# A change to a kernel

A Trainium2 kernel in raw Bass. Each change is traced through the code before it is run; then its result is given, and at the end why.

## The inputs

From the reference program:

~~~python
D_MODEL = 1024
BATCH = 1
SEQ = 1024
DEPTH = 1
HYENA_WIDTH = D_MODEL // 2
ATTN_WIDTH = D_MODEL - HYENA_WIDTH
ATTN_HEAD_DIM = 64
ATTN_HEADS = ATTN_WIDTH // (2 * ATTN_HEAD_DIM)
IN_WIDTH = 3 * HYENA_WIDTH + 3 * ATTN_WIDTH
FILTER_EMB_DIM = 33
FILTER_ORDER = 64
FILTER_TARGET = 1e-2
FILTER_FAST_DECAY_PCT = 0.3
FILTER_SLOW_DECAY_PCT = 1.5
D_FF = 4 * D_MODEL
ROPE_THETA = 10000.0
Q_BLOCK = 128
NORM_EPS = 1e-6
SUBLN_EPS = 1e-5
F32 = jnp.float32
_first_inputs = first_inputs
_narrow_inputs = first_inputs
BRANCH_WIDTH = D_MODEL // 4
N_BRANCHES = 3
SB_HEADS = 4
SB_HEAD_DIM = BRANCH_WIDTH // SB_HEADS
SB_BLOCK = 128
HGRN_HEADS = 4
HGRN_HEAD_DIM = BRANCH_WIDTH // HGRN_HEADS
HGRN_EXP_CLIP = 60.0
GLA_HEADS = 4
GLA_VALUE_DIM = BRANCH_WIDTH // GLA_HEADS
GLA_KEY_DIM = GLA_VALUE_DIM // 2
GLA_KEY_WIDTH = GLA_HEADS * GLA_KEY_DIM
GLA_GATE_RANK = 16
GLA_TAU = 16.0
CHUNK = 64
NORM_EPS_2 = 1e-5
DEEPNORM_ALPHA = (2 * DEPTH) ** 0.25
HEAD_DIM = 64
def setup_inputs(seed=0):
    out = dict(first_inputs(seed))
    for name, value in second_inputs(seed + 1).items():
        if name != "x":
            out[name + "_2"] = value
    for name, value in third_inputs(seed + 2).items():
        if name != "x":
            out[name + "_3"] = value
    return out
def setup_inputs(seed=0):
    import zlib
    import numpy as np
    out = dict(_drawn_inputs(seed))
    spreads = {}
    factors = {'lam_k2': 8.0, 'gla_gate_b_2': 5.481}
    for name, (base, spread) in spreads.items():
        noise = np.random.default_rng([zlib.crc32(name.encode()), seed]).standard_normal(out[name].shape)
        drawn = base * np.exp(spread * noise) if base else spread * noise
        out[name] = jnp.asarray(drawn.astype(out[name].dtype))
    for name, factor in factors.items():
        out[name] = (out[name] * factor).astype(out[name].dtype)
    return out
~~~

## The kernel

This version passes the check below. Parts that the changes do not touch are left out, as marked.

~~~python
import math
from contextlib import ExitStack
import numpy as np
import concourse.bass as bass
from concourse import mybir
P = 128
T = 1024
HT = 512
D = 1024
KD = D // P
F32 = mybir.dt.float32
ALU = mybir.AluOpType
ACT = mybir.ActivationFunctionType
AX = mybir.AxisListType
class Stage:
# ... lines 16 to 28 left out
    def sem(self, name):
        self.sems.append(self.nc.alloc_semaphore(f"{self.name}_{name}"))
        return self.sems[-1]
class Chain:
    def __init__(self, eng, sem):
        self.eng, self.sem, self.done, self.base, self.n = eng, sem, 0, 0, 0
    def step(self, ins):
        self.n += 1
        ins.then_inc(self.sem, 1)
        self.eng.wait_ge(self.sem, self.base + self.n)
    def loop(self, i, per):
        self.base, self.n = self.done + i * per, 0
    def looped(self, times, per):
        assert self.n == per, (self.n, per)
        self.done += times * per
        self.base, self.n = self.done, 0
# ... lines 45 to 55 left out
def project(nc, name, act, KT, w, J, KC, dst=None, out=None, epilogue="copy",
            norm=None, feed=None, also=None):
# ... lines 58 to 60 left out
    with Stage(nc, name) as r:
        W = [r.sb(f"w{s}", [P, KC * P + extra]) for s in range(2)]
# ... lines 63 to 75 left out
        own = r.sem("dve_own")
# ... lines 77 to 80 left out
        if norm is not None:
# ... lines 82 to 85 left out
            gained, sq_ready, sq_used, var_ready, rstd_ready, act_own = (
# ... lines 87 to 103 left out
        with nc.Block() as block:
# ... lines 105 to 152 left out
            def _(dve):
# ... lines 154 to 164 left out
                def take(i, u):
                    dve.wait_ge(chunks, (i * 2 + u + 1) * NCH + 2)
                    if epilogue == "copy" and out is not None:
                        dve.wait_ge(ev_free[u], i * 16 + 16)
                        if norm is None:
                            ins = nc.vector.tensor_copy(ev[u][:, :], acc[u][:, :])
                        else:
                            ins = nc.vector.tensor_tensor(ev[u][:, :], acc[u][:, :], rstd[:, :], ALU.mult)
# ... lines 173 to 248 left out
def normalise(nc, name, src, dst, ones, gain, eps, add_to=None, beta=None):
    with Stage(nc, name) as r:
# ... lines 251 to 257 left out
        own, act_own = r.sem("dve_own"), r.sem("act_own")
# ... lines 259 to 311 left out
def head_norm(nc, name, src, dsts, heads_ones, width, gain, eps, scale=1.0, gate=None, gate_kind=None,
# ... lines 313 to 315 left out
    with Stage(nc, name) as r:
        X, G, A = ([r.sb(f"{n}{s}", [P, T]) for s in range(3)] for n in "xga")
# ... lines 318 to 330 left out
        with nc.Block() as block:
# ... lines 332 to 382 left out
            def _(dve):
                ch = Chain(dve, own)
                for j in range(N):
                    ins = nc.vector.tensor_scalar(scaled_gain[:, j:j + 1], gain[j], scales[j], None, ALU.mult)
# ... lines 387 to 395 left out
                def finish(j):
# ... lines 397 to 402 left out
                    ins = nc.vector.scalar_tensor_tensor(x, x, scaled_gain[:, j:j + 1], rstd[j % 2][:, :],
                                                         ALU.mult, ALU.mult)
                    if beta is not None:
                        ch.step(ins)
                        ins = nc.vector.tensor_scalar(x, x, beta[j], None, ALU.add)
# ... lines 408 to 436 left out
HW = 512
HC = HW // P
FO = 64
# ... lines 440 to 450 left out
    jobs = [("norm", 0)]
# ... lines 452 to 454 left out
def first_projection(nc, xT, gain, ones, ident, w, attn_rows, taps, x0_rows, g_rows, g_nat, zT, w1, w2, w3, w4, cols,
                     decay, sum_f, dif_f):
    jobs = first_jobs()
    ring_order = [job for job in jobs if job[0] != "tile"]
    ring_no = {job: n for n, job in enumerate(ring_order)}
    with Stage(nc, "first") as r:
# ... lines 461 to 463 left out
        W = [r.sb(f"w{s}", [P, KD * P]) for s in range(2)]
        ev = [r.sb(f"ev{s}", [P, T]) for s in range(2)]
        raw, x1 = r.sb("raw", [P, T]), r.sb("x1", [P, T])
# ... lines 467 to 470 left out
        C, dec, bw = r.sb("cols", [FO, 4]), r.sb("dec", [P, KD, HW]), r.sb("bw", [P, HW])
        acc = [r.ps(f"acc{s}", [P, T]) for s in range(2)]
        ring = [r.ps(f"ring{s}", [P, KD, P]) for s in range(2)]
# ... lines 474 to 481 left out
        made = r.sem("ring_made")
        freed = [r.sem(f"ring_freed{s}") for s in range(2)]
        arg_ready, h_ready, own, act_own = (r.sem(n) for n in ("arg_ready", "h_ready", "dve_own", "act_own"))
        def flat(job):
            return ring[ring_no[job] % 2][:, :, :].rearrange("p c t -> p (c t)")
        def await_made(eng, job):
            eng.wait_ge(made, ring_no[job] + 1)
        with nc.Block() as block:
# ... lines 490 to 502 left out
            def _(pe):
                for job in jobs:
# ... lines 505 to 544 left out
                    else:
                        pe.wait_ge(g_ready, m + 1)
                        by_parity = g[m % 2][:, :].rearrange("p (m e) -> p e m", e=2)
# ... lines 548 to 552 left out
            def _(act):
# ... lines 554 to 560 left out
                for job in jobs:
# ... lines 562 to 565 left out
                    elif what == "turn":
                        await_made(act, job)
                        nc.scalar.activation(g_nat[:, :, m * P:(m + 1) * P], ring[ring_no[job] % 2][:, :, :], ACT.Copy)\
                          .then_inc(freed[ring_no[job] % 2], 1)
            @block.vector
            def _(dve):
                ch = Chain(dve, own)
# ... lines 573 to 576 left out
                nc.vector.tensor_scalar(sq[0][:, :], flat(("norm", 0)), 1.0 / D, EPS, ALU.mult, ALU.add)\
# ... lines 578 to 580 left out
                dve.sem_inc(freed[0], 1)
                def convolve(dst, a, c):
                    t = taps_sb[:, a * HC + c, :]
                    ch.step(nc.vector.tensor_scalar(dst[:, :], raw[:, :], t[:, 1:2], t[:, 3:4], ALU.mult, ALU.add))
                    ch.step(nc.vector.scalar_tensor_tensor(dst[:, 1:T], raw[:, 0:T - 1], t[:, 0:1], dst[:, 1:T],
                                                           ALU.mult, ALU.add))
                    return nc.vector.scalar_tensor_tensor(dst[:, 0:T - 1], raw[:, 1:T], t[:, 2:3], dst[:, 0:T - 1],
                                                          ALU.mult, ALU.add)
                for job in jobs:
                    what, m = job
                    if what == "tile":
                        dve.wait_ge(tile_done, m + 1)
                        if m < 12:
                            c, a = divmod(m, 3)
                            if m == 0:
                                dve.wait_ge(params_in, 16 * 8)
                            ch.step(nc.vector.tensor_tensor(raw[:, :], acc[m % 2][:, :], rstd[:, :], ALU.mult))
# ... lines 598 to 605 left out
                            else:
                                if c >= 2:
                                    dve.wait_ge(g_sent[c % 2], 16 * (c // 2))
                                    dve.wait_ge(made, ring_no[("turn", c - 2)] + 1)
# ... lines 610 to 620 left out
                    elif what == "layer":
                        await_made(dve, job)
                        a, q = arg[:, :], turns[:, :]
                        ch.step(nc.vector.tensor_scalar(a, flat(job)[0:FO, :], C[:, m:m + 1], C[:, 3:4], ALU.add, ALU.mult))
                        dve.sem_inc(freed[ring_no[job] % 2], 1)
# ... lines 626 to 631 left out
                    elif what == "filters":
                        await_made(dve, job)
# ... lines 634 to 636 left out
                        dve.sem_inc(freed[ring_no[job] % 2], 1)
                        ch.step(nc.vector.tensor_tensor(dif_f[:, m, :], sum_f[:, m, :], bw[:, :], ALU.subtract))
                        ch.step(nc.vector.tensor_tensor(sum_f[:, m, :], sum_f[:, m, :], bw[:, :], ALU.add))
            @block.gpsimd
            def _(pool):
                for m in range(24):
                    if m < 12:
                        c, a = divmod(m, 3)
# ... lines 645 to 650 left out
                    else:
                        pool.wait_ge(ev_ready, m - 11)
                        pool.dma_start(attn_rows[m - 12], ev[m % 2][:, :]).then_inc(ev_sent[m % 2], 16)
                for s in range(2):
                    pool.wait_ge(x0_sent[s], 16 * 2)
# ... lines 656 to 715 stand in the diff
    with Stage(nc, "ca") as r:
        SP = r.sb("spec", [P, 2 * KD, HW])
        W = [r.sb(f"w{s}", [P, 4, FT * P]) for s in range(2)]
        raw = [r.sb(f"raw{s}", [P, HW]) for s in range(2)]
        SG, FL, tmp = r.sb("signal", [P, 2, 2, HW]), r.sb("filter", [P, 2, 2, HW]), r.sb("tmp", [P, 4, HW])
        Q, K_ = ([r.sb(f"{n}{s}", [P, T]) for s in range(2)] for n in "qk")
        Xr, C, S_ = r.sb("xr", [P, T]), r.sb("cos", [P, T]), r.sb("sin", [P, T])
        VT = r.sb("vt", [P, T])
        V = [r.sb(f"v{s}", [P, KD, P]) for s in range(2)]
        Pr = [[r.sb(f"p{c}{s}", [P, T]) for s in range(2)] for c in range(2)]
        PT = r.sb("pt", [P, KD, P])
        Y = [r.sb(f"y{s}", [P, T]) for s in range(2)]
        sq, rstd, fix = r.sb("sq", [P, T]), r.sb("rstd", [P, T]), r.sb("fix", [P, T])
        st = r.sb("st", [P, 2, 8])
        bcol, scaled_gain, neg_lam = r.sb("bias", [P, HC]), r.sb("gain", [P, 4]), r.sb("neg_lam", [P, 1])
# ... lines 731 to 733 left out
        ring = [r.ps(f"ring{s}", [P, HT]) for s in range(2)]
        inverse = (sum_f, dif_f)
        xg = [w[:, :, :].rearrange("p a c -> p (a c)") for w in W]
        t1 = tmp[:, :, :].rearrange("p a c -> p (a c)")[:, 0:T]
        conv_out = [x[:, :, :, :].rearrange("p a b c -> p (a b c)")[:, 0:T] for x in (SG, FL)]
        once_in = r.sem("once_in")
        w_in, xg_in = ([r.sem(f"{n}_in{s}") for s in range(2)] for n in ("w", "xg"))
        inv_in = [r.sem(f"inv_in{odd}") for odd in range(2)]
# ... lines 742 to 761 stand in the diff
                half = HD // 2
                def load_rope(h, which):
                    n = 2 * h + which
                    rows, x = ((q_rows, Q), (k_rows, K_))[which]
                    if h >= 2:
                        sp.wait_ge(scored[0], 8 * (h - 1))
                        sp.wait_ge(scored[1], 8 * (h - 1))
                    if n:
                        sp.wait_ge(roped, n)
                    sp.dma_start(x[h % 2][:, :], rows[h]).then_inc(rope_in, 16)
                    for e in range(4):
                        sp.dma_start(Xr[e * half:(e + 1) * half, :], rows[h][(e ^ 1) * half:((e ^ 1) + 1) * half, :])\
                          .then_inc(rope_in, 16)
                def load_wave(f):
                    if f >= 2:
                        await_made(sp, ("even", f - 2, 3))
                    sp.dma_start(W[f % 2][:, :, :], fwd[f]).then_inc(w_in[f % 2], 16)
                def load_inverse(odd):
                    await_made(sp, ("even", FT - 1, 2 + odd))
                    sp.dma_start(inverse[odd][:, :, :], inv[:, odd * KD:(odd + 1) * KD, :]).then_inc(inv_in[odd], 16)
                def load_xg(c):
                    if c < 2:
                        await_made(sp, ("even", FT - 2 + c, 3))
                    else:
                        sp.wait_ge(conv_ready, c - 1)
                    sp.dma_start(xg[c % 2][:, 0:T], x0_rows[c]).then_inc(xg_in[c % 2], 16)
                    sp.dma_start(xg[c % 2][:, T:2 * T], g_rows[c]).then_inc(xg_in[c % 2], 16)
                load_wave(0)
                for dst, x in ((C[:, :], cos), (S_[:, :], sin), (bcol[:, :], bias),
                               (L[:, :, :], lam4.rearrange("(a n) d -> a n d", a=1).broadcast_to([P, 4, HD]))):
                    sp.dma_start(dst, x).then_inc(once_in, 16)
                load_rope(0, 0)
# ... lines 794 to 808 stand in the diff
                            sp.wait_ge(turned, turn_no[("values", h, 1)] + 1)
                            sp.dma_start(VT[:, :], v_rows[h + 1]).then_inc(v_in, 16)
# ... lines 811 to 822 stand in the diff
                        _, f, q = job
                        odd = int(what == "odd")
                        if q == 0 and odd:
                            pe.wait_ge(w_in[f % 2], 16 * (f // 2 + 1))
                        x = (g_nat, g_nat, sum_f, dif_f)[q]
                        for k in range(FT):
                            mm = nc.tensor.matmul(bank(job), W[f % 2][:, q % 2 * 2 + odd, k * P:(k + 1) * P],
# ... lines 830 to 842 stand in the diff
                        nc.tensor.matmul(bank(job), ones[:, :], sq[:, half * HT:(half + 1) * HT], start=True, stop=True)\
                          .then_inc(made, 1)
                    elif what == "values":
                        _, h, b = job
                        pe.wait_ge(v_in, 16 * (h + 1))
# ... lines 848 to 851 left out
                    elif what == "scores":
                        _, h, i = job
                        no = 8 * h + i
                        if i == 0:
                            pe.wait_ge(roped, 2 * h + 2)
                        for c in range(2):
                            pe.wait_ge(exp_done[c], no)
                        for half in range(2):
                            cs = slice(half * HT, (half + 1) * HT)
                            for c in range(2):
                                e = slice(c * HD, (c + 1) * HD)
                                mm = nc.tensor.matmul(S[c][:, cs], Q[h % 2][e, i * P:(i + 1) * P], K_[h % 2][e, cs],
# ... lines 864 to 866 left out
                    elif what == "turn":
# ... lines 868 to 875 left out
                    elif what == "out":
                        _, h, i = job
                        no = 8 * h + i
                        pe.wait_ge(turn_kept, turn_no[("turn", h, i, 1)] + 1)
# ... lines 880 to 882 left out
                        mm.then_inc(o_made, 1)
            @block.scalar
            def _(act):
                ach = Chain(act, act_own)
                act.wait_ge(dots_ready, 1)
# ... lines 888 to 895 stand in the diff
                        nc.scalar.activation(raw[q % 2][:, :], bank(job), ACT.Copy).then_inc(raw_ready, 1)
                        act.wait_ge(raw_ready, 4 * f + q + 1)
                        act.sem_inc(free(job), 1)
                    elif what == "exps":
                        _, h, i = job
                        no = 8 * h + i
                        for c in range(2):
                            act.wait_ge(maxed[c], no + 1)
                            if no >= 2:
                                _, hb, ib = "turn", *divmod(no - 2, 8)
                                act.wait_ge(turned, turn_no[("turn", hb, ib, 1)] + 1)
                            nc.scalar.activation(Pr[c][no % 2][:, :], S[c][:, :], ACT.Exp, bias=st[:, no % 2, c:c + 1],
                                                 scale=scale, accum_out=st[:, no % 2, 2 + c:3 + c]).then_inc(exp_done[c], 1)
                    elif what == "values":
# ... lines 910 to 914 left out
                    elif what == "turn":
# ... lines 916 to 919 left out
                    elif what == "square":
                        h = job[1]
                        act.wait_ge(o_kept, 8 * (h + 1))
                        if h:
                            act.wait_ge(y_ready, h)
                        nc.scalar.activation(sq[:, :], Y[h % 2][:, :], ACT.Square).then_inc(squared, 1)
                    elif what == "finish":
# ... lines 927 to 930 left out
            def _(dve):
                ch = Chain(dve, own)
                dve.wait_ge(once_in, 16 * 4)
                ch.step(nc.vector.tensor_tensor(pr[:, :, :], L[:, 0:4:2, :], L[:, 1:4:2, :], ALU.mult))
                nc.vector.tensor_reduce(dots[:, :], pr[:, :, :], AX.X, ALU.add).then_inc(dots_ready, 1)
                ch.step(nc.vector.tensor_scalar(scaled_gain[:, :], gain[:, :], 1.0 - lam_init, None, ALU.mult))
                dve.wait_ge(lam_exp, 1)
                ch.step(nc.vector.tensor_tensor(neg_lam[:, :], dots[:, 1:2], dots[:, 0:1], ALU.subtract))
# ... lines 939 to 1003 stand in the diff
                        for c in range(2):
                            dve.wait_ge(scored[c], no + 1)
                            m = st[:, no % 2, c:c + 1]
                            ch.step(nc.vector.tensor_reduce(m, S[c][:, :], AX.X, ALU.max))
                            nc.vector.tensor_scalar(m, m, -scale, None, ALU.mult).then_inc(maxed[c], 1)
                    elif what == "weigh":
                        _, h, i = job
                        no = 8 * h + i
                        for c in range(2):
                            dve.wait_ge(exp_done[c], no + 1)
                        s, p0, p1 = no % 2, Pr[0][no % 2][:, :], Pr[1][no % 2][:, :]
                        ch.step(nc.vector.reciprocal(st[:, s, 4:6], st[:, s, 2:4]))
# ... lines 1016 to 1022 stand in the diff
                        if i == 0 and h >= 2:
                            dve.wait_ge(y_sent[h % 2], 16 * (h // 2))
                        nc.vector.tensor_copy(Y[h % 2][:, i * P:(i + 1) * P], O[:, :]).then_inc(o_kept, 1)
                    elif what == "norm":
                        _, h, half = job
                        await_made(dve, job)
                        nc.vector.tensor_scalar(sq[:, half * HT:(half + 1) * HT], bank(job), 1.0 / P, EPS2, ALU.mult, ALU.add)\
                          .then_inc(var_ready, 1)
                        dve.wait_ge(var_ready, 2 * h + half + 1)
                        dve.sem_inc(free(job), 1)
                    elif what == "finish":
                        h = job[1]
                        dve.wait_ge(rstd_ready, h + 1)
                        newton(nc, ch, rstd[:, :], sq[:, :], fix[:, :])
                        y = Y[h % 2][:, :]
                        nc.vector.scalar_tensor_tensor(y, y, scaled_gain[:, h:h + 1], rstd[:, :], ALU.mult, ALU.mult)\
                          .then_inc(y_ready, 1)
# ... lines 1040 to 1057 stand in the diff
    sc = HD ** -0.5
    assert math.frexp(sc)[0] == 0.5
    with Stage(nc, "stick") as r:
        Q, K_, VT, G, SG, Y = ([r.sb(f"{n}{s}", [P if n == "vt" else HD, T]) for s in range(2)]
                               for n in ("q", "k", "vt", "g", "sg", "y"))
        V = [r.sb(f"v{s}", [P, KD, HD]) for s in range(2)]
# ... lines 1064 to 1070 left out
        names = ("padded", "v_turned", "v_ready", "sig_ready", "silu_ready", "q_scaled", "stored", "dve_own",
                 "act_own", "pool_own", "z_ready", "exp_ready", "log_ready", "sp_ready", "lb_ready", "run_ready", "tail_ready", "logw_ready",
                 "w_ready", "pv_done", "y_ready")
        (padded, v_turned, v_ready, sig_ready, silu_ready, q_scaled, stored, dve_own, act_own, pool_own, z_ready, exp_ready, log_ready,
         sp_ready, lb_ready, run_ready, tail_ready, logw_ready, w_ready, pv_done, y_ready) = (r.sem(n) for n in names)
# ... lines 1076 to 1089 left out
        with nc.Block() as block:
            @block.sync
            def _(sp):
                def fetch(h, s):
                    for dst, src in ((Q, q), (K_, k), (VT, v), (G, gate)):
                        sp.dma_start(dst[s][0:HD, :], src[h]).then_inc(loaded[s], 16)
                def send(h, s):
                    sp.wait_ge(y_ready, y_done(h, 1))
                    sp.dma_start(y[h], Y[s][:, :]).then_inc(stored, 16)
# ... lines 1099 to 1109 left out
            def _(pe):
# ... lines 1111 to 1113 left out
                with pe.Fori(0, H // 2) as i:
                    def score(h, s, n):
                        g, b = todo[n]
                        z, q_ = Z[n % 3], Q[s][:, g * HT:(g + 1) * HT]
                        keys = K_[s][:, b * P:(b + 1) * P]
# ... lines 1119 to 1139 left out
                    def values(h, s, n):
                        g, b = todo[n]
                        pe.wait_ge(w_ready, done(h, n))
                        if first(n):
                            pe.wait_ge(y_ready, y_done(h, g) - 1)
# ... lines 1145 to 1204 left out
            def _(dve):
# ... lines 1206 to 1209 left out
                for s in range(2):
                    nc.vector.memset(first_w[s][:, :], 0.0)
                    ins = nc.vector.memset(VT[s][HD:P, :], 0.0)
                ins.then_inc(padded, 1)
                with dve.Fori(0, H // 2) as i:
# ... lines 1215 to 1223 left out
                    def sum_up(h, n):
# ... lines 1225 to 1228 left out
                        if e > a:
                            ins = nc.vector.tensor_copy(run[n % 3][:, a:e], s_[:, a:e])
                        if e < HT:
                            dve.wait_ge(run_ready, done(h, n - 1))
                            ins = nc.vector.tensor_tensor(run[n % 3][:, e:], run[(n - 1) % 3][:, e:], s_[:, e:], ALU.add)
# ... lines 1234 to 1240 left out
                    def finish(h, s, g):
# ... lines 1242 to 1274 left out
    jobs = [("pre", 2, 0)]
# ... lines 1276 to 1278 left out
        jobs += [("values", u, j) for j in tiles]
# ... lines 1280 to 1285 left out
def recurrences(nc, z_rows, q_rows, lb_logits, cr, w2, gb, cq, ck, v_rows, y_rows, masks, ident, act_in, w, out):
    CH, NC_ = P, T // P
    jobs = lin_jobs()
# ... lines 1289 to 1294 left out
    with Stage(nc, "lin") as r:
        Kt, Qt, cum = ([r.sb(f"{n}{u}", [P, T]) for u in range(3)] for n in ("k", "q", "cum"))
        tmp = [r.sb(f"tmp{s}", [P, T]) for s in range(4)]
        D, X = tmp[0:2], tmp[2:4]
# ... lines 1299 to 1301 left out
        VT = [r.sb(f"vt{s}", [P, T]) for s in range(2)]
# ... lines 1303 to 1306 left out
        M = r.sb("masks", [P, 6, P])
        lo, so, lb, nlb = (r.sb(n, [P, 2]) for n in ("lo", "so", "lb", "nlb"))
        R_, W2, GB = r.sb("r", [16, T]), r.sb("w2", [16, P]), r.sb("gb", [P, 1])
        W = [r.sb(f"w{s}", [P, KD * P]) for s in range(2)]
        ev = [r.sb(f"ev{s}", [P, T]) for s in range(2)]
        yo = [r.sb(f"yo{s}", [P, T]) for s in range(2)]
        ring = [r.ps(f"ring{s}", [P, NC_, P]) for s in range(3)]
# ... lines 1314 to 1319 left out
        made = r.sem("jobs_made")
        freed = [r.sem(f"ring_freed{s}") for s in range(3)]
        half_done, half_taken = r.sem("half_done"), r.sem("half_taken")
        ev_sent = [r.sem(f"ev_sent{s}") for s in range(2)]
        y_sent = [r.sem(f"y_sent{s}") for s in range(2)]
        dve_own, act_own, pool_own = r.sem("dve_own"), r.sem("act_own"), r.sem("pool_own")
# ... lines 1326 to 1347 left out
        def await_made(eng, job):
            eng.wait_ge(made, at[job] + 1)
# ... lines 1350 to 1363 left out
        with nc.Block() as block:
# ... lines 1365 to 1379 left out
                    if job[0] == "values" and tile_no(*job[1:]) < 2:
# ... lines 1381 to 1398 left out
            def _(pe):
                done = 0
                def gate_quarters(until):
                    nonlocal done
                    while done < until:
                        half, part = divmod(done, 2)
# ... lines 1405 to 1416 left out
                def scores(job, x, y, u, j):
# ... lines 1418 to 1506 left out
            def _(act):
# ... lines 1508 to 1552 left out
                for n, job in enumerate(jobs):
# ... lines 1554 to 1566 left out
                    if what == "values":
# ... lines 1568 to 1571 left out
                        for h in range(2):
                            e = slice(h * HD, (h + 1) * HD)
                            ins = nc.scalar.activation(v[:, :, 2 * j + h, e], buf(job)[:, :, e], ACT.Copy)
# ... lines 1575 to 1582 left out
                    if what in (6, 7):
# ... lines 1584 to 1588 left out
                        for lo_ in range(0, P, b):
                            rows, cs = slice(lo_, lo_ + b // 2), slice(lo_ + b // 2, lo_ + b)
                            ins = nc.scalar.activation(a_view(u, j, rows, cs), score_view(job, rows, cs), ACT.Copy)
# ... lines 1592 to 1603 left out
            def _(dve):
# ... lines 1605 to 1655 left out
                def keep(n, job):
# ... lines 1657 to 1697 left out
def merge(nc, branches, w_up, gates, dst):
    with Stage(nc, "merge") as r:
        Y = r.sb("y", [P, 6, T])
        W = [r.sb(f"w{s}", [P, 3, 2 * P]) for s in range(2)]
        G = [r.sb(f"g{s}", [P, 3, T]) for s in range(2)]
        sig = r.sb("sig", [P, 3, T])
        t1, t2 = r.sb("t1", [P, T]), r.sb("t2", [P, T])
        acc = [r.ps(f"acc{n}", [P, T]) for n in range(3)]
        y_in, used, taken, sig_ready, own = (r.sem(n) for n in ("y_in", "used_and_2", "taken", "sig_ready", "own"))
# ... lines 1707 to 1763 left out
        own = r.sem("own")
# ... lines 1765 to 1775 left out
        loaded, own, act_own, x_ready, log_ready, c_ready, stored = (
            r.sem(n) for n in ("loaded", "own", "act_own", "x_ready", "log_ready", "c_ready", "stored"))
# ... lines 1778 to 1811 left out
def rwkv_inputs(nc, proj, loras, params, mu_lora, chunk_starts, heads_ones, out, act_in, w, more):
    COLS = ("mu_r", "mu_k", "mu_v", "w0", "a0", "k_k", "k_a", "r_k")
    with Stage(nc, "rwin") as r:
# ... lines 1815 to 1819 left out
        R, K_, V, Dd, E, C, LW, A, KK, SQ, Tm = (r.sb(n, [P, T]) for n in names)
# ... lines 1821 to 1825 left out
        W = [r.sb(f"w{s}", [P, KD * P]) for s in range(2)]
# ... lines 1827 to 1830 left out
        half_done, half_taken, gate_ready, pool_own = (
            r.sem(n) for n in ("half_done_and_4", "half_taken_and_2", "gate_ready", "pool_own"))
        col = {n: PR[:, i:i + 1] for i, n in enumerate(COLS)}
        once, mixed, squashed, loaded, own, act_own = (
            r.sem(n) for n in ("once", "lora_mixed", "lora_squashed", "loaded", "own", "act_own"))
# ... lines 1836 to 2031 left out
    jobs = [("values", h // 2, b) for b in range(2)] if h % 2 == 0 else []
# ... lines 2033 to 2044 left out
    jobs, taken = b[:FIRST], FIRST
    for n, job in enumerate(a):
# ... lines 2047 to 2051 left out
def rwkv_and_fox(nc, src, q, k, v, masks_in, wide_in, causal_in, ident, wkv, fox):
    NP = RH // 2
    RW_NAMES = [name for step in RWKV_STEPS for name in step]
    MASKED = ("md", "nd", "mo", "mak")
    jobs = mix_jobs()
# ... lines 2057 to 2063 left out
    with Stage(nc, "mix") as r:
        still = ("at", "bt", "kt", "bh", "kh", "v")
# ... lines 2066 to 2079 left out
        Q, K_ = ([r.sb(f"{n}{s}", [HD + 2, T]) for s in range(2)] for n in "qk")
        VT = r.sb("vt", [P, T])
        V = [r.sb(f"v{s}", [P, KD, P]) for s in range(2)]
        Pr = [r.sb(f"p{s}", [P, T]) for s in range(2)]
        PT = r.sb("pt", [P, KD, P])
        Y = [r.sb(f"y{s}", [P, T]) for s in range(2)]
        st = r.sb("st", [P, 2, 4])
        bank = [r.ps(f"bank{n}", [P, NP, P]) for n in range(4)]
        S, TP, O = r.ps("s", [P, T]), r.ps("tp", [P, 4, P]), r.ps("o", [P, HT])
        made = {n: r.sem("made_" + n) for n in RW_NAMES}
        kept = {n: r.sem("kept_" + n) for n in (*RW_NAMES, "md", "nd", "p1", "x")}
        consts_in, zeroed, decay_ready = (r.sem(n) for n in ("consts_in", "zeroed", "decay_ready"))
        y_sent = [r.sem(f"y_sent{s}") for s in range(2)]
# ... lines 2093 to 2096 left out
        v_in, scored, maxed, exp_done, weighed, turned, turn_kept, o_made, o_kept, own = (
            r.sem(n) for n in ("v_in", "scored", "maxed", "exp_done", "weighed", "turned", "turn_kept", "o_made",
                               "o_kept", "own"))
# ... lines 2100 to 2479 left out
    FT = KD // 2
# ... lines 2481 to 2575 left out
def build(nc, a, c, outT):
    def scratch(name, shape):
        return nc.dram_tensor(name, shape, F32, kind="Internal").ap()
# ... lines 2579 to 2588 left out
    with Stage(nc, "main") as m:
# ... lines 2590 to 2596 left out
        t1, ty, hyena = tile_rows(proj1), tile_rows(y1), tile_rows(hyena1)
# ... lines 2598 to 2606 left out
        with Stage(nc, "stream") as stream:
            X = stream.sb("x", [P, KD, T])
            with Stage(nc, "out1") as q:
                Y, M = q.sb("y", [P, KD, T]), q.sb("m", [P, KD, T])
# ... lines 2611 to 2693 left out
    for which, group in enumerate((laid, consts)):
# ... lines 2695 to 2702 left out
~~~

## The check

Each version is built for the chip and then run in the instruction-level simulator with its race detector on. The run must end, and the outputs must be finite and agree with the reference within bounds. A version can fail by a data race, a semaphore race, a deadlock, NaN or inf, wrong values, a read of memory that it has not written, or a refusal by the build. The simulator fills memory that was never written with NaN and refuses most reads of bytes that still belong to an earlier tile.

## Change 1, to the kernel above

~~~diff
--- before.py
+++ after.py
@@ -656,60 +656,69 @@
                     pool.wait_ge(g_sent[s], 16 * 2)
                     pool.wait_ge(ev_sent[s], 16 * 6)
 HD = 64
-CA_COST = {"odd": 3.4, "even": 3.4, "blend": 0.0, "back": 6.9, "values": 0.5, "scores": 2.0, "turn": 0.5, "out": 1.8,
-           "norm": 0.9}
-CA_LEAD = 8
-def wave_jobs():
-    jobs = []
+CA_LEAD = 6
+def wave_units():
+    units = []
     for f in range(KD // 2):
         for q in range(4):
-            jobs += [("odd", f, q), ("even", f, q)]
+            units += [(("odd", f, q), [("stash", f, q)]), (("even", f, q), [("combine", f, q)])]
             if q == 2:
-                jobs.append(("blend", f, 0))
-        jobs += [("blend", f, n) for n in range(1, 4)]
-    return jobs + [("back", c, odd) for c in range(HC) for odd in range(2)]
-def diff_jobs():
-    jobs = []
-    for h in range(4):
-        jobs += [("rope", h, 0), ("rope", h, 1)] if h == 0 else []
-        jobs += [("values", h, 0), ("values", h, 1), ("scores", h, 0), ("exps", h, 0)]
-        for i in range(8):
-            jobs.append(("weigh", h, i))
-            if i < 7:
-                jobs.append(("scores", h, i + 1))
-            jobs += [("turn", h, i, 0), ("turn", h, i, 1)]
-            if i < 7:
-                jobs.append(("exps", h, i + 1))
-            jobs.append(("out", h, i))
-            if h and i == 0:
-                jobs.append(("square", h - 1))
-            if h and i == 1:
-                jobs += [("norm", h - 1, 0), ("norm", h - 1, 1)]
-            if h and i == 2:
-                jobs.append(("finish", h - 1))
-            if h < 3 and i in (4, 5):
-                jobs.append(("rope", h + 1, i - 4))
-    return jobs + [("square", 3), ("norm", 3, 0), ("norm", 3, 1), ("finish", 3)]
+                units[-1][1].append(("blend", f, 0))
+        units[-1][1].extend(("blend", f, n) for n in range(1, 4))
+    for c in range(HC):
+        for odd in range(2):
+            units += [(("back", c, odd, 0), []), (("back", c, odd, 1), [("restore", c, odd)])]
+    return units
 def conv_attend_jobs():
-    a, b = wave_jobs(), diff_jobs()
-    cost_a, cost_b = (sum(CA_COST.get(job[0], 0.0) for job in x) for x in (a, b))
-    jobs, a = a[:CA_LEAD], a[CA_LEAD:]
-    done_a, done_b = sum(CA_COST[job[0]] for job in jobs), 0.0
-    while a or b:
-        if b and (not a or done_b / cost_b <= done_a / cost_a):
-            jobs.append(b.pop(0))
-            done_b += CA_COST.get(jobs[-1][0], 0.0)
-        else:
-            jobs.append(a.pop(0))
-            done_a += CA_COST[jobs[-1][0]]
-    return jobs
+    units = wave_units()
+    jobs, behind, used = [], [], 0
+    def unit():
+        nonlocal used, behind
+        jobs.extend(behind)
+        behind = []
+        if used < len(units):
+            job, behind = units[used]
+            jobs.append(job)
+            used += 1
+    jobs += [("rope", 0, 0), ("rope", 0, 1)]
+    for _ in range(CA_LEAD):
+        unit()
+    jobs += [("values", 0, 0), ("values", 0, 1), ("scores", 0, 0), ("exps", 0, 0)]
+    unit()
+    for n in range(32):
+        h, i = divmod(n, 8)
+        jobs.append(("weigh", h, i))
+        if n + 1 < 32:
+            jobs.append(("scores", *divmod(n + 1, 8)))
+        if n:
+            jobs.append(("keep", *divmod(n - 1, 8)))
+        unit()
+        jobs += [("turn", h, i, 0), ("turn", h, i, 1)]
+        if n + 1 < 32:
+            jobs.append(("exps", *divmod(n + 1, 8)))
+        if h < 3 and i in (3, 4):
+            jobs.append(("rope", h + 1, i - 3))
+        if used < CA_LEAD + 1 + (n + 1) * (len(units) - CA_LEAD - 1) // 32:
+            unit()
+        jobs.append(("out", h, i))
+        if h < 3 and i == 7:
+            jobs += [("values", h + 1, 0), ("values", h + 1, 1)]
+        if h and i == 1:
+            jobs.append(("square", h - 1))
+        if h and i == 2:
+            jobs += [("norm", h - 1, 0), ("norm", h - 1, 1)]
+        if h and i == 3:
+            jobs.append(("finish", h - 1))
+    while used < len(units) or behind:
+        unit()
+    return jobs + [("keep", 3, 7), ("square", 3), ("norm", 3, 0), ("norm", 3, 1), ("finish", 3)]
 def conv_and_attend(nc, fwd, inv, g_nat, sum_f, dif_f, bias, x0_rows, g_rows, q_rows, k_rows, v_rows, cos, sin, lam4,
                     lam_init, gain, ident, ones, y_rows):
     jobs = conv_attend_jobs()
     FT = KD // 2
-    WAVE = ("odd", "even", "back")
-    ring_order = [job for job in jobs if job[0] in (*WAVE, "norm")]
-    ring_no = {job: n for n, job in enumerate(ring_order)}
+    WAVE = ("odd", "even")
+    ring_order = [job for job in jobs if job[0] in (*WAVE, "norm") or job[0] == "back" and job[3] == 0]
+    ring_no = {job[:3]: n for n, job in enumerate(ring_order)}
     turn_order = [job for job in jobs if job[0] in ("values", "turn")]
     turn_no = {job: n for n, job in enumerate(turn_order)}
     scale = HD ** -0.5
@@ -742,20 +751,21 @@
         rope_in, roped, v_in = r.sem("rope_in"), r.sem("roped"), r.sem("v_in")
         made = r.sem("ring_made")
         freed = [r.sem(f"ring_freed{s}") for s in range(2)]
-        raw_ready, combined, spec_ready, conv_ready = (
-            r.sem(n) for n in ("raw_ready", "combined", "spec_ready", "conv_ready"))
+        raw_ready, combined, blended, conv_ready = (
+            r.sem(n) for n in ("raw_ready", "combined", "blended", "conv_ready"))
         conv_sent, y_sent = ([r.sem(f"{n}_sent{s}") for s in range(2)] for n in ("conv", "y"))
         scored, maxed, exp_done = ([r.sem(f"{n}{c}") for c in range(2)] for n in ("scored", "maxed", "exp_done"))
         weighed, turned, turn_kept, o_made, o_kept = (
             r.sem(n) for n in ("weighed", "turned", "turn_kept", "o_made", "o_kept"))
         squared, var_ready, rstd_ready, y_ready = (r.sem(n) for n in ("squared", "var_ready", "rstd_ready", "y_ready"))
-        dots_ready, lam_exp, own, act_own = (r.sem(n) for n in ("dots_ready", "lam_exp", "dve_own", "act_own"))
+        dots_ready, lam_exp, own, act_own, pool_own = (
+            r.sem(n) for n in ("dots_ready", "lam_exp", "dve_own", "act_own", "pool_own"))
         def bank(job):
-            return ring[ring_no[job] % 2][:, :]
+            return ring[ring_no[job[:3]] % 2][:, :]
         def await_made(eng, job):
-            eng.wait_ge(made, ring_no[job] + 1)
+            eng.wait_ge(made, ring_no[job[:3]] + 1)
         def free(job):
-            return freed[ring_no[job] % 2]
+            return freed[ring_no[job[:3]] % 2]
         with nc.Block() as block:
             @block.sync
             def _(sp):
@@ -794,15 +804,25 @@
                 sp.dma_start(VT[:, :], v_rows[0]).then_inc(v_in, 16)
                 load_wave(1)
                 load_rope(0, 1)
+                def store_conv(c):
+                    sp.wait_ge(conv_ready, c + 1)
+                    sp.dma_start(y_rows[c], conv_out[c % 2]).then_inc(conv_sent[c % 2], 16)
+                def store_head(h):
+                    sp.wait_ge(y_ready, h + 1)
+                    sp.dma_start(y_rows[4 + h], Y[h % 2][:, :]).then_inc(y_sent[h % 2], 16)
                 for job in jobs:
-                    if job[0] == "even" and job[2] == 3 and job[1] + 2 < FT:
+                    if job[0] == "combine" and job[2] == 3 and job[1] + 2 < FT:
                         load_wave(job[1] + 2)
-                    if job[0] == "even" and job[1] == FT - 1 and job[2] >= 2:
+                    if job[0] == "combine" and job[1] == FT - 1 and job[2] >= 2:
                         load_inverse(job[2] - 2)
-                    if job[0] == "even" and job[1] >= FT - 2 and job[2] == 3:
+                    if job[0] == "combine" and job[1] >= FT - 2 and job[2] == 3:
                         load_xg(job[1] - FT + 2)
-                    if job[0] == "back" and job[2] == 1 and job[1] + 2 < HC:
-                        load_xg(job[1] + 2)
+                    if job[0] == "restore" and job[2] == 1:
+                        store_conv(job[1])
+                        if job[1] + 2 < HC:
+                            load_xg(job[1] + 2)
+                    if job[0] == "finish" and job[1] < 3:
+                        store_head(job[1])
                     if job[0] == "out" and job[1] < 3:
                         h, i = job[1], job[2]
                         if i == 0:
@@ -811,12 +831,16 @@
                             load_rope(h + 1, 0)
                         if i == 4:
                             load_rope(h + 1, 1)
+                store_head(3)
+                for s in range(2):
+                    sp.wait_ge(conv_sent[s], 32)
+                    sp.wait_ge(y_sent[s], 32)
             @block.tensor
             def _(pe):
                 for job in jobs:
                     what = job[0]
-                    if what in (*WAVE, "norm"):
-                        n = ring_no[job]
+                    if what in (*WAVE, "norm") or what == "back" and job[3] == 0:
+                        n = ring_no[job[:3]]
                         if n >= 2:
                             pe.wait_ge(freed[n % 2], n // 2)
                     if what in ("odd", "even"):
@@ -830,13 +854,14 @@
                                                   x[:, odd * FT + k, :], start=k == 0, stop=k == FT - 1)
                         mm.then_inc(made, 1)
                     elif what == "back":
-                        _, c, odd = job
+                        _, c, odd, part = job
                         pe.wait_ge(inv_in[odd], 16)
-                        pe.wait_ge(spec_ready, FT)
-                        for k in range(KD):
+                        pe.wait_ge(blended, 4 * FT)
+                        for k in range(4 * part, 4 * part + 4):
                             mm = nc.tensor.matmul(bank(job), SP[:, odd * KD + k, c * P:(c + 1) * P], inverse[odd][:, k, :],
                                                   start=k == 0, stop=k == KD - 1)
-                        mm.then_inc(made, 1)
+                        if part:
+                            mm.then_inc(made, 1)
                     elif what == "norm":
                         _, h, half = job
                         pe.wait_ge(squared, h + 1)
@@ -888,8 +913,9 @@
                 nc.scalar.activation(dots[:, :], dots[:, :], ACT.Exp).then_inc(lam_exp, 1)
                 for job in jobs:
                     what = job[0]
-                    if what == "odd":
+                    if what == "stash":
                         _, f, q = job
+                        job = ("odd", f, q)
                         await_made(act, job)
                         if 4 * f + q >= 2:
                             act.wait_ge(combined, 4 * f + q - 1)
@@ -939,65 +965,39 @@
                 ch.step(nc.vector.tensor_scalar(neg_lam[:, :], neg_lam[:, :], -lam_init, None, ALU.add))
                 def tt(dst, a, b, op):
                     return nc.vector.tensor_tensor(dst, a, b, op)
-                def wave(job):
-                    what = job[0]
-                    if what == "even":
-                        _, f, q = job
-                        await_made(dve, job)
-                        dve.wait_ge(raw_ready, 4 * f + q + 1)
-                        dst = (SG, SG, FL, FL)[q]
-                        tt(dst[:, 0, q % 2, :], bank(job), raw[q % 2][:, :], ALU.add)
-                        tt(dst[:, 1, q % 2, :], bank(job), raw[q % 2][:, :], ALU.subtract).then_inc(combined, 1)
-                        dve.wait_ge(combined, 4 * f + q + 1)
-                        dve.sem_inc(free(job), 1)
-                    elif what == "blend":
-                        _, f, n = job
-                        for s in range(2):
-                            re, im = tmp[:, s, :], tmp[:, 2 + s, :]
-                            c, d, h, e = SG[:, s, 0, :], SG[:, s, 1, :], FL[:, s, 0, :], FL[:, s, 1, :]
-                            if n == 0:
-                                tt(re, h, c, ALU.mult)
-                                ins = tt(im, h, d, ALU.mult)
-                            elif n == 1:
-                                tt(d, e, d, ALU.mult)
-                                ins = tt(c, e, c, ALU.mult)
-                            elif n == 2:
-                                tt(re, re, d, ALU.subtract)
-                                ins = tt(im, im, c, ALU.add)
-                            else:
-                                op = (ALU.add, ALU.subtract)[s]
-                                tt(SP[:, s * KD + 2 * f, :], tmp[:, 0, :], tmp[:, 1, :], op)
-                                ins = tt(SP[:, s * KD + 2 * f + 1, :], tmp[:, 2, :], tmp[:, 3, :], op)
-                        ch.step(ins)
-                        if n == 3:
-                            dve.sem_inc(spec_ready, 1)
-                    else:
-                        _, c, odd = job
-                        by_parity = t1.rearrange("p (m e) -> p e m", e=2)
-                        if odd == 0:
-                            dve.wait_ge(xg_in[c % 2], 32 * (c // 2 + 1))
-                            ch.step(nc.vector.tensor_scalar(t1, xg[c % 2][:, T:2 * T], bcol[:, c:c + 1], None, ALU.mult))
-                        await_made(dve, job)
-                        ch.step(nc.vector.scalar_tensor_tensor(by_parity[:, odd, :], bank(job), 1.0 / T, by_parity[:, odd, :],
-                                                               ALU.mult, ALU.add))
-                        dve.sem_inc(free(job), 1)
-                        if odd:
-                            if c >= 2:
-                                dve.wait_ge(conv_sent[c % 2], 16 * (c // 2))
-                            tt(conv_out[c % 2], t1, xg[c % 2][:, 0:T], ALU.mult).then_inc(conv_ready, 1)
-                            dve.wait_ge(conv_ready, c + 1)
+                def combine(f, q):
+                    job, dst = ("even", f, q), (SG, SG, FL, FL)[q]
+                    await_made(dve, job)
+                    dve.wait_ge(raw_ready, 4 * f + q + 1)
+                    if f:
+                        dve.wait_ge(blended, 4 * (f - 1) + (3 if q < 2 else 2))
+                    tt(dst[:, 0, q % 2, :], bank(job), raw[q % 2][:, :], ALU.add)
+                    tt(dst[:, 1, q % 2, :], bank(job), raw[q % 2][:, :], ALU.subtract).then_inc(combined, 1)
+                    dve.wait_ge(combined, 4 * f + q + 1)
+                    dve.sem_inc(free(job), 1)
+                def restore(c, odd):
+                    job = ("back", c, odd)
+                    by_parity = t1.rearrange("p (m e) -> p e m", e=2)
+                    if odd == 0:
+                        dve.wait_ge(xg_in[c % 2], 32 * (c // 2 + 1))
+                        if c == 0:
+                            dve.wait_ge(blended, 4 * FT)
+                        ch.step(nc.vector.tensor_scalar(t1, xg[c % 2][:, T:2 * T], bcol[:, c:c + 1], None, ALU.mult))
+                    await_made(dve, job)
+                    ch.step(nc.vector.scalar_tensor_tensor(by_parity[:, odd, :], bank(job), 1.0 / T, by_parity[:, odd, :],
+                                                           ALU.mult, ALU.add))
+                    dve.sem_inc(free(job), 1)
+                    if odd:
+                        if c >= 2:
+                            dve.wait_ge(conv_sent[c % 2], 16 * (c // 2))
+                        tt(conv_out[c % 2], t1, xg[c % 2][:, 0:T], ALU.mult).then_inc(conv_ready, 1)
+                        dve.wait_ge(conv_ready, c + 1)
                 for job in jobs:
                     what = job[0]
-                    if what in ("even", "blend", "back"):
-                        wave(job)
-                    elif what == "rope":
-                        _, h, which = job
-                        x, n = (Q, K_)[which][h % 2][:, :], 2 * h + which
-                        dve.wait_ge(rope_in, 80 * (n + 1))
-                        tt(x, x, C[:, :], ALU.mult)
-                        ch.step(tt(Xr[:, :], Xr[:, :], S_[:, :], ALU.mult))
-                        tt(x, x, Xr[:, :], ALU.add).then_inc(roped, 1)
-                        dve.wait_ge(roped, n + 1)
+                    if what == "combine":
+                        combine(*job[1:])
+                    elif what == "restore":
+                        restore(*job[1:])
                     elif what == "scores":
                         _, h, i = job
                         no = 8 * h + i
@@ -1016,7 +1016,7 @@
                         ch.step(nc.vector.tensor_scalar(st[:, s, 5:6], st[:, s, 5:6], neg_lam[:, 0:1], None, ALU.mult))
                         ch.step(nc.vector.tensor_scalar(p1, p1, st[:, s, 5:6], None, ALU.mult))
                         nc.vector.scalar_tensor_tensor(p0, p0, st[:, s, 4:5], p1, ALU.mult, ALU.add).then_inc(weighed, 1)
-                    elif what == "out":
+                    elif what == "keep":
                         _, h, i = job
                         no = 8 * h + i
                         dve.wait_ge(o_made, no + 1)
@@ -1040,18 +1040,40 @@
                         dve.wait_ge(y_ready, h + 1)
             @block.gpsimd
             def _(pool):
+                ch = Chain(pool, pool_own)
+                def tt(dst, a, b, op):
+                    return nc.gpsimd.tensor_tensor(dst, a, b, op)
+                pool.wait_ge(once_in, 16 * 4)
                 for job in jobs:
-                    if job[0] == "back" and job[2] == 1:
-                        c = job[1]
-                        pool.wait_ge(conv_ready, c + 1)
-                        pool.dma_start(y_rows[c], conv_out[c % 2]).then_inc(conv_sent[c % 2], 16)
-                    elif job[0] == "finish":
-                        h = job[1]
-                        pool.wait_ge(y_ready, h + 1)
-                        pool.dma_start(y_rows[4 + h], Y[h % 2][:, :]).then_inc(y_sent[h % 2], 16)
-                for s in range(2):
-                    pool.wait_ge(conv_sent[s], 32)
-                    pool.wait_ge(y_sent[s], 32)
+                    if job[0] == "rope":
+                        _, h, which = job
+                        x, n = (Q, K_)[which][h % 2][:, :], 2 * h + which
+                        pool.wait_ge(rope_in, 80 * (n + 1))
+                        tt(x, x, C[:, :], ALU.mult)
+                        ch.step(tt(Xr[:, :], Xr[:, :], S_[:, :], ALU.mult))
+                        tt(x, x, Xr[:, :], ALU.add).then_inc(roped, 1)
+                        pool.wait_ge(roped, n + 1)
+                    elif job[0] == "blend":
+                        _, f, n = job
+                        pool.wait_ge(combined, 4 * f + (3 if n == 0 else 4))
+                        for s in range(2):
+                            re, im = tmp[:, s, :], tmp[:, 2 + s, :]
+                            c, d, h, e = SG[:, s, 0, :], SG[:, s, 1, :], FL[:, s, 0, :], FL[:, s, 1, :]
+                            if n == 0:
+                                tt(re, h, c, ALU.mult)
+                                ins = tt(im, h, d, ALU.mult)
+                            elif n == 1:
+                                tt(d, e, d, ALU.mult)
+                                ins = tt(c, e, c, ALU.mult)
+                            elif n == 2:
+                                tt(re, re, d, ALU.subtract)
+                                ins = tt(im, im, c, ALU.add)
+                            else:
+                                op = (ALU.add, ALU.subtract)[s]
+                                tt(SP[:, s * KD + 2 * f, :], tmp[:, 0, :], tmp[:, 1, :], op)
+                                ins = tt(SP[:, s * KD + 2 * f + 1, :], tmp[:, 2, :], tmp[:, 3, :], op)
+                        ins.then_inc(blended, 1)
+                        pool.wait_ge(blended, 4 * f + n + 1)
 def stick_breaking(nc, q, k, v, gate, y, H, ident, later, ones, before):
     todo = [(g, b) for g in range(2) for b in range(4 * g + 3, -1, -1)]
     NB = len(todo)
~~~

### Trace

1. The diff, hunk by hunk.
- Scheduler: `wave_jobs`/`diff_jobs` become `wave_units` and a new `conv_attend_jobs`. The job kinds `stash`, `combine`, `restore` and `keep` are new, and `back` is split into parts 0 and 1.
- `ring_order` holds `odd`, `even`, `norm` and `back` part 0. `ring_no` is keyed by `job[:3]`.
- Semaphores: `spec_ready` becomes `blended`, and `pool_own` is new.
- sync: load triggers are renamed, and the output stores `store_conv` and `store_head` move here from Pool.
- tensor: the ring wait is taken only at `back` part 0. `back` waits `blended, 4 * FT`, four matmuls per part, and increments `made` only at part 1.
- scalar: `odd` becomes `stash`.
- vector: `even` becomes `combine`, `back` becomes `restore`, `out` becomes `keep`. `rope` and `blend` leave.
- gpsimd: takes `rope` (Q, K_, Xr, C, S_) and `blend` (SG, FL, tmp, SP).

2. Operands of the moved Pool work: are they legal there? Q, K_, Xr, C, S_, SG, FL, tmp and SP all come from `r.sb`, so they are SBUF. The Trainium skill's PSUM page bars GpSimd from PSUM. `bank(job)` is read only by `combine`, `restore` and `norm` on vector and by `stash` on scalar. The operands are legal.

3. `blend` on Pool against `combine` on vector. Blend n=0 needs SG for q=0,1 and FL's q=2 half, and it waits `combined` at 4f+3. The others wait 4f+4. In reverse, `combine` for f=1, q=0 waits `blended` at 4*0+3 = 3, after n=2 has last read SG. For q=2,3 it waits 2, after n=1 has last read FL. For f=3, q=0 the value is 11. Reads of SG and FL therefore precede the overwrites.

4. `blend` results. tmp is also t1, written by vector at `restore(0, 0)` behind `blended` at 16, the final value of 4 blends for each of 4 f. SP is read by `back` after the same 16. Inside Pool, each blend ends with `pool.wait_ge(blended, 4 * f + n + 1)`, so n=1 to n=2 to n=3 is covered. All operands of one element share a partition, so the cross-core staleness of the Trainium skill's GPSIMD page does not arise.

5. `rope` on Pool. It waits `rope_in` at 80*(n+1): one DMA plus four, 16 each, giving 80. It waits `once_in` at 64 once for C and S_. The add reads x and Xr after `ch.step` on the second product. The first product has no increment of its own, and it is ahead of the awaited one on the same cores and partitions. Xr's next load waits `roped` at n, and `pool.wait_ge(roped, n + 1)` ends the job.

6. Schedule counts. Wave units: 4 f times 4 q times 2 = 32. Back units: 4 c times 2 odd times 2 parts = 16. The total is 48. Seven units go before the loop. Trip n calls `unit()` once, then again if `used < 7 + (n + 1) * 41 // 32`.
- n=0: used 8, target 8.
- n=1: 9, target 9.
- n=3: 11 against target 7+5 = 12, so a second call gives 12.
The target grows by 1 or 2 per trip, so after trip n `used` equals 7 + floor(41(n+1)/32). At n=31 it is 48.

7. Where do the norm pairs fall? `norm` is appended at i=2, h≥1: n = 10, 18 and 26.
- n=10: floor(451/32) = 14, used 21, last unit index 20, which is `("odd", 2, 2)`.
- n=18: floor(779/32) = 24, used 31, index 30, `("odd", 3, 3)`.
- n=26: floor(1107/32) = 34, used 41, index 40. Back index 40−32 = 8 = 2*(2c+odd)+part gives c=2, odd=0, part=0: `("back", 2, 0, 0)`.

8. Question for n=10 and n=18: the second norm needs the bank of the pending `odd`, whose `stash` is still in `behind`. Does scalar reach `stash` without PE moving on? The stash is emitted at the next `unit()` in trip n+1, ahead of that trip's turn and exps. Before it come weigh, scores and keep, which scalar does not perform. `made` was incremented by the `odd`, and `combined` at 4f+q−1 rests on earlier combines. Scalar copies, increments `free`, and PE's second norm goes on. These two trips close.

9. The third pair, n=26. Ring numbers: 32 wave jobs, norms of heads 0 and 1 (4), and backs (0,0), (0,1), (1,0), (1,1) (4) come earlier. So `back(2, 0)` is 40, `norm(2, 0)` is 41, `norm(2, 1)` is 42. Slots 40 and 42 share ring0.
- PE issues part 0 of `back(2, 0)`: four matmuls, and no `made`, since `if part:` is false.
- PE reaches norm 41: `pe.wait_ge(freed[n % 2], n // 2)` asks freed[1] ≥ 20. Slot 39 is freed by `restore(1, 1)`, which was flushed from `behind` before unit 40, so this passes. The norm matmul increments `made`.
- PE reaches norm 42: it asks freed[0] ≥ 21. Slots 0, 2, …, 40 are 21 slots, so this needs slot 40 freed, by `restore(2, 0)`.

10. Can `restore(2, 0)` run? It is in the list attached to unit 41, `("back", 2, 0, 1)`, and enters `jobs` only with the call after that, in trip 27 or later. In vector's order `norm(2, 0)` comes first. It runs `await_made(dve, job)`, asking `made` ≥ 42. With rings 0 to 39 complete, `made` is 40, and norm 41 raises it to 41. The missing increment is `back(2, 0)` part 1, which PE issues after norm 42. So vector stands at `made` ≥ 42 with 41, and PE stands at freed[0] ≥ 21 with 20.

11. Could another engine break it? `freed` is incremented by scalar only at `stash`, and all 16 stashes for `odd` slots are already in the earlier part of the list. None is owed to slot 40. `made` is incremented only by PE. Scalar's later work and sync's stores wait on these two. Nothing releases the cycle, and it rests on program order alone, so it holds on every schedule.

12. Remaining places, briefly. `load_inverse` waits the `made` of `even(3, 2)` and `even(3, 3)`, after the last reads of sum_f and dif_f by their q. `load_rope(h+1, ·)` is triggered at out i=0 and i=4, and its Pool job is listed at i=3 and i=4 of the same head; neither load needs its own rope, and the load at i=4 waits `roped` for `rope(h+1, 0)`, which is listed at i=3, so no cycle shows there. The out/keep bank handshake lies in lines left out. The norm pair for head 3 comes after `while used < len(units) or behind`, so all backs and restores precede it.

13. Weighing: steps 3 to 5 and 8 leave no earlier fault in the printed lines, and the trips before n=26 progress. The split `back` holds ring0 across the norm pair of head 2. Step 9 makes PE wait for a free that step 10 places behind PE's own later matmuls. The forecast is a deadlock, certain on every schedule.

Verdict before the run: it deadlocks (chance of passing: 3 in 100).

### Result

The version deadlocked.

~~~text
DeadlockException: Deadlock detected!
simulate(): machine quiescent with 6 timeline(s) still parked — deadlock:
  Core 0: PE waits for DVE, DVE waits for PE.
  The program has branches, so an instruction said to be still to come may never run.
  Core 0: PE is stuck at I-2322 (EventSemaphore, just before kernel.py:868): ca_ring_freed0 (Sem111) is 20 and must be >= 21. DVE I-3728 (EventSemaphore, just before kernel.py:1015) would add 1, but comes 3 instructions after I-3722, where DVE is stuck; 3 more instructions would add to it.
  Core 0: DVE is stuck at I-3722 (TensorScalarPtr, kernel.py:1029): ca_ring_made (Sem110) is 41 and must be >= 42. PE I-2323 (Matmult, kernel.py:868) would add 1, but comes 1 instruction after I-2322, where PE is stuck; 6 more instructions would add to it.
  Core 0: SP is stuck at I-1258 (DMACopy, kernel.py:812): ca_y_ready (Sem135) is 2 and must be >= 3. DVE I-3755 (TensorScalarPtr, kernel.py:1038) would add 1, but comes 17 instructions after I-3722, where DVE is stuck; 1 more instruction would add to it.
  Core 0: ACT is stuck at I-2954 (EventSemaphore, just before kernel.py:945): ca_turned (Sem128) is 62 and must be >= 63. PE I-2341 (Matmult, kernel.py:898) would add 1, but comes 16 instructions after I-2322, where PE is stuck; 9 more instructions would add to it.
  ... the rest is left out
~~~

## Trying a fix

Steps 9 and 10 found it: PE stands at `ca_ring_freed0` 20 of 21, DVE at `ca_ring_made` 41 of 42. The repair must list both the second `back` part and its `restore` before the norm pair; delaying the pair one trip would leave `restore(2, 0)` behind it.

~~~diff
--- before.py
+++ after.py
@@ -707,4 +707,8 @@
             jobs.append(("square", h - 1))
         if h and i == 2:
+            if units[used - 1][0][3:] == (0,):
+                unit()
+            jobs += behind
+            behind = []
             jobs += [("norm", h - 1, 0), ("norm", h - 1, 1)]
         if h and i == 3:
~~~

At n=26 the list becomes `back(2, 0)` part 1, `restore(2, 0)`, then the norms, so slot 40 is freed before DVE awaits norm 41. `used` is 42 after that trip and still reaches 48. At n=10 and n=18 only a `stash` moves earlier, and its waits rest on earlier jobs. The later backs, head 3's last keeps and the final stores have not run yet, so a hidden second fault remains possible. Chance of passing: 87 in 100.

The patched version passed the check.

The pass confirms the order from the third pair to the final stores in the simulator; it was not run on a chip. The patch cures the fault. It changes the spacing: part 1 moves from trip 27 to trip 26, `restore(2, 0)` from trip 28 to trip 26, and part 0 of `back(2, 1)` from trip 28 to trip 27. At n=10 and n=18 no engine's order changes. "The repair must list both" is too strong: the pair could also precede part 0, once `restore(1, 1)` is flushed.

## Why change 1 failed

The rule comes from the code: ring numbers follow issue order and `made` counts completions, so a split producer must close before a second later user of the two-slot ring. Where one engine consumes both, the split job's consumer must also be listed before that user's consumer. Before the change one `back` job ran all eight matmuls and DVE consumed the same job, so nothing fell between.

A chip would hang too: both waits are unsatisfiable semaphore waits, which the Trainium skill's page on debugging hangs lists as a cause of kernel hangs (not run).

The trace in hindsight. Steps 7, 9 and 10 decided it. Step 10 names the increment of `back(2, 0)` part 1 as missing: it is the one that slots 0 to 41 still lack. The message names instead the next increment in PE's order, that of `norm(2, 1)`'s matmul, I-2323, which PE's own wait holds back. The cycle and its values stand. The result settles that the pairs at n=10 and n=18 get through, as step 8 argued, since the run stopped at head 2's pair. Step 12 left the `out`/`keep` bank handshake to lines not printed; the patched version's pass finds no fault there in the simulator, but settles nothing about the chip.

To carry over. When an accumulation is split into two scheduled parts that hold one slot of a ring, list every other user of that ring placed between the first part and the job that frees the slot, and compute its `freed` and `made` thresholds from the issue order.
